# A change to a kernel

A Trainium2 kernel in Tile for eight cores. Each change is traced through the code before it is run; then its result is given, and at the end why.

## The inputs

From the reference program:

~~~python
D_MODEL = 1024
BATCH = 1
SEQ = 1024
DEPTH = 1
MEM_LEN = 256
CONV_CH = D_MODEL
CONV_K = 31
DIFF_HEADS = D_MODEL // 128
DIFF_HEAD_DIM = 64
DIFF_V_DIM = 2 * DIFF_HEAD_DIM
DIFF_WIDTH = DIFF_HEADS * DIFF_V_DIM
X_HEADS = 4
X_HEAD_DIM = D_MODEL // X_HEADS
X_WIDTH = X_HEADS * X_HEAD_DIM
N_BRANCH = 3
Q_BLOCK = 128
IN_SIZES = (
    2 * CONV_CH,
    CONV_CH,
    DIFF_WIDTH,
    DIFF_WIDTH,
    DIFF_WIDTH,
    DIFF_WIDTH,
    X_WIDTH,
    X_WIDTH,
    N_BRANCH * D_MODEL,
)
IN_COLS = sum(IN_SIZES)
IN_SPLITS = tuple(int(c) for c in np.cumsum(IN_SIZES)[:-1])
kernel_name = "hybrid_conformer_diffattn_memxattn_gated"
_drawn_inputs = setup_float32
def setup_float32(seed: int = 0) -> dict:
    key = jax.random.key(0)
    ks = jax.random.split(key, 24)
    f32 = jnp.float32
    L, D = DEPTH, D_MODEL
    def nrm(k, shape, scale):
        return jax.random.normal(k, shape, f32) * scale
    def gain(k, shape):
        return 1.0 + 0.05 * jax.random.normal(k, shape, f32)
    return {
        "x": jax.random.normal(ks[0], (BATCH, SEQ, D), f32),
        "mem": jax.random.normal(ks[1], (BATCH, MEM_LEN, D), f32),
        "norm_g": gain(ks[2], (L, D)),
        "mem_norm_g": gain(ks[3], (L, D)),
        "w_in": nrm(ks[4], (L, D, IN_COLS), D ** -0.5),
        "conv_dw": nrm(ks[5], (L, CONV_K, CONV_CH), CONV_K ** -0.5),
        "conv_dw_b": nrm(ks[6], (L, CONV_CH), 0.02),
        "conv_ln_g": gain(ks[7], (L, CONV_CH)),
        "conv_ln_b": nrm(ks[8], (L, CONV_CH), 0.02),
        "w_conv_proj": nrm(ks[9], (L, CONV_CH, D), CONV_CH ** -0.5),
        "diff_qn_g": gain(ks[10], (L, DIFF_HEAD_DIM)),
        "diff_kn_g": gain(ks[11], (L, DIFF_HEAD_DIM)),
        "lambda_q1": nrm(ks[12], (L, DIFF_HEAD_DIM), 0.1),
        "lambda_k1": nrm(ks[13], (L, DIFF_HEAD_DIM), 0.1),
        "lambda_q2": nrm(ks[14], (L, DIFF_HEAD_DIM), 0.1),
        "lambda_k2": nrm(ks[15], (L, DIFF_HEAD_DIM), 0.1),
        "diff_subln_g": gain(ks[16], (L, DIFF_V_DIM)),
        "w_diff_proj": nrm(ks[17], (L, DIFF_WIDTH, D), DIFF_WIDTH ** -0.5),
        "w_mem_kv": nrm(ks[18], (L, D, 2 * X_WIDTH), D ** -0.5),
        "x_qn_g": gain(ks[19], (L, X_HEAD_DIM)),
        "x_kn_g": gain(ks[20], (L, X_HEAD_DIM)),
        "w_x_proj": nrm(ks[21], (L, X_WIDTH, D), X_WIDTH ** -0.5),
        "w_out": nrm(ks[22], (L, D, D), D ** -0.5),
    }
def setup_float32(seed=0):
    import zlib
    import numpy as np
    out = dict(_drawn_inputs(seed))
    spreads = {}
    factors = {'mem_norm_g': 8.0,
     'conv_dw_b': 7.5,
     'conv_ln_g': 15.86,
     'conv_ln_b': 41.654,
     'diff_qn_g': 4.55,
     'diff_kn_g': 4.884,
     'lambda_q1': 3.276,
     'lambda_q2': 200.0,
     'diff_subln_g': 13.503,
     'x_qn_g': 8.0,
     'x_kn_g': 8.0}
    for name, (base, spread) in spreads.items():
        noise = np.random.default_rng([zlib.crc32(name.encode()), seed]).standard_normal(out[name].shape)
        drawn = base * np.exp(spread * noise) if base else spread * noise
        out[name] = __import__('jax').numpy.asarray(drawn.astype(out[name].dtype))
    for name, factor in factors.items():
        out[name] = (out[name] * factor).astype(out[name].dtype)
    return out
def setup_inputs():
    return {k: jnp.asarray(v).astype(jnp.bfloat16) for k, v in setup_float32(0).items()}
~~~

## The kernel

This version passes the check below.

~~~python
import numpy as np
import concourse.bass as bass
from concourse import mybir
from concourse.libnrt import PhysicalAddress, get_dma_mask_from_physical, logical_to_physical_core_id
BF = mybir.dt.bfloat16
F32 = mybir.dt.float32
H16 = mybir.dt.float16
AF = mybir.ActivationFunctionType
OP = mybir.AluOpType
AX = mybir.AxisListType
G8 = ("core_a", "core_b", "hbm")
GROUPS = [list(range(8))]
SET_N = "natural_log_exp_and_others"
SET_S = "silu_and_others"
SET_E = "exp_and_others"
def input_shard_spec():
    return {
        "conv_dw": (None, None, G8),
        "conv_dw_b": (None, G8),
    }
def gather_and_store(tc, cc, sems, oall, oact, store):
    for arm in tc.SwitchCoreId([mybir.EngineType.Pool, mybir.EngineType.SP], n=256):
        rank = arm.logical % 8
        phys = [logical_to_physical_core_id(arm.logical - rank + i, arm.node_id_4 & 1, trn_type="TRN2")
                for i in range(8)]
        pa = PhysicalAddress.from_phys(phys[0])
        masks = [get_dma_mask_from_physical(p, phys[0]) for p in phys]
        for n, sem in enumerate(sems):
            cc.remote_dma(oall[:, 1 - n // 2, n % 2, rank], oact[:, 1 - n // 2, n % 2], remote_sem=sem, pid=pa.pnc, routing_id=pa.rid,
                          dma_engine_mask=masks[rank])
        if rank == 0:
            for n, sem in enumerate(sems):
                cc.wait_inc(sem, sum(m.bit_count() for m in masks), acquire=[oall[:, 1 - n // 2, n % 2]])
                store(n)
def kernel(tc, ins, outs):
    nc = tc.nc
    out = outs[0]
    ds = bass.ds
    slopes = nc.inline_tensor(
        np.repeat((2.0 ** -np.arange(1, 9)).astype(np.float32)[:, None], 128, 1), name="slopes"
    )
    with (
        tc.sbuf_pool(name="persist", bufs=1) as P,
        tc.sbuf_pool(name="work", bufs=2) as W,
        tc.psum_pool(name="psum", bufs=1) as PS,
        tc.manual_schedule(),
    ):
        def mm(dt=F32):
            return PS.tile([128, 512] if dt == F32 else [128, 1024], dt, name="mm", tag="mm", bufs=3)
        def big(dt=F32):
            return PS.tile([128, 1024] if dt == F32 else [128, 2048], dt, name="s", tag="s", bufs=2)
        pid = nc.sync.partition_id()
        hoff = (pid // 2) * 256
        c128 = pid * 128
        pe_half = nc.tensor.partition_id() % 2
        hT = P.tile([128, 2, 8, 8, 64], H16, name="hT", tag="hT")
        cin = P.tile([128, 8, 2, 128], BF, name="cin")
        xin = P.tile([128, 8, 2, 64], BF, name="xin")
        din = P.tile([128, 2, 8, 64], BF, name="din")
        xo = P.tile([128, 1024], BF, name="xo", tag="xo")
        xrows = ins["x"][0].rearrange("(h t) f -> h t f", h=2)
        for h in range(2):
            nc.sync.dma_start(out=xo[64 * h:64 * h + 64], in_=xrows[h, ds(pid * 64, 64)])
        memn = P.tile([128, 2, 1024], BF, name="memn", tag="e4", bufs=2)
        nc.sync.dma_start(out=memn[:], in_=ins["mem"][0].rearrange("(b p) f -> p b f", p=128))
        win = ins["w_in"][0].rearrange("(k p) c -> p k c", p=128)
        wkv = ins["w_mem_kv"][0].rearrange("(k p) c -> p k c", p=128)
        def load_w(name, src, width=128):
            t = P.tile([128, 8, width], BF, name=name, tag=f"w{width}", bufs=7 if width == 128 else 4)
            nc.sync.dma_start(out=t[:], in_=src)
            return t
        wxk = load_w("wxk", wkv[:, :, ds(hoff, 256)], 256)
        wxv = load_w("wxv", wkv[:, :, ds(1024 + hoff, 256)], 256)
        wb = load_w("wb", win[:, :, ds(1024 + c128, 128)])
        slope = P.tile([128, 1], F32, name="slope")
        nc.sync.dma_start(out=slope[:], in_=slopes[ds(pid, 1), :].rearrange("a p -> p a"))
        ident = P.tile([128, 128], BF, name="ident")
        nc.gpsimd.memset(ident[:], 1.0)
        nc.gpsimd.affine_select(out=ident[:], in_=ident[:], compare_op=OP.is_equal, fill=0.0, base=0,
                                pattern=[[-1, 128]], channel_multiplier=1)
        idh = P.tile([128, 128], H16, name="idh")
        nc.gpsimd.tensor_copy(idh[:], ident[:])
        eps6 = P.tile([128, 1], F32, name="eps6")
        nc.gpsimd.memset(eps6[:], 1e-6)
        eps5 = P.tile([128, 1], F32, name="eps5")
        nc.gpsimd.memset(eps5[:], 1e-5)
        vec = P.tile([128, 72], F32, name="vec")
        cols = {}
        def col(key):
            return vec[:, cols[key][0]:cols[key][0] + cols[key][1]]
        def vrows(specs, base):
            n = sum(k for _, _, k, _ in specs)
            t = P.tile([n, 128], BF, name=f"vr{base}")
            r0 = 0
            for eng, key, k, srcs in specs:
                w = 128 // len(srcs)
                for j, src in enumerate(srcs):
                    eng.dma_start(out=t[r0:r0 + k, w * j:w * j + w], in_=src)
                cols[key] = (base + r0, k)
                r0 += k
            return t, n
        def vk(key):
            return [ins[key][0].rearrange("(k p) -> k p", p=128)]
        vrA, nA = vrows([(nc.scalar, "norm_g", 8, vk("norm_g")), (nc.scalar, "mem_norm_g", 8, vk("mem_norm_g")),
                         (nc.scalar, "x_kn_g", 2, vk("x_kn_g"))], 0)
        nc.scalar.preload_act_table_set(SET_N)
        vrB, nB = vrows([(nc.scalar, "conv_dw", 31, [ins["conv_dw"][0]]), (nc.scalar, "conv_dw_b", 1, vk("conv_dw_b")),
                         (nc.gpsimd, "conv_ln_g", 8, vk("conv_ln_g")), (nc.gpsimd, "conv_ln_b", 8, vk("conv_ln_b")),
                         (nc.gpsimd, "x_qn_g", 2, vk("x_qn_g")), (nc.gpsimd, "diff_subln_g", 1, vk("diff_subln_g")),
                         (nc.gpsimd, "diff_qn_g", 1, [ins["diff_qn_g"][:]] * 2),
                         (nc.gpsimd, "diff_kn_g", 1, [ins["diff_kn_g"][:]] * 2)], nA)
        o256 = P.tile([128, 128], BF, name="o256")
        nc.gpsimd.memset(o256[:], 1.0 / 256)
        ng, mg, xkg = col("norm_g"), col("mem_norm_g"), col("x_kn_g")
        def rstd(dst, src, scale, eps):
            nc.scalar.activation(dst, src, AF.Ln, bias=eps[:], scale=scale)
            nc.scalar.activation(dst, dst, AF.Exp, scale=-0.5)
        with tc.collective(
            replica_groups=GROUPS,
            shared_outs=[hT[:], cin[:], xin[:], din[:]],
            sems=7,
            stream="main",
        ) as cc:
            sems = list(cc.sems)
            def bcast(dst, src, cc=cc, sems=sems, **pat):
                s = sems.pop(0)
                inc = cc.remote_dma_broadcast_einops(dst, src, remote_sem=s, **pat)
                cc.wait_inc(s, inc, acquire=[dst])
            pv = mm(BF)
            nc.tensor.transpose(pv[:, 0:nA], vrA[:], ident[0:nA, 0:nA])
            nc.vector.tensor_copy(vec[:, 0:nA], pv[:, 0:nA])
            junk = P.tile([128, 1024], BF, name="junk", tag="vn")
            ss = P.tile([128, 1], F32, name="ss")
            xh = P.tile([128, 1024], H16, name="xh", tag="xh")
            hs = P.tile([128, 2, 8, 64], H16, name="hs", tag="hs")
            nc.vector.tensor_tensor_reduce(junk[:], xo[:], xo[:], 1.0, 0.0, OP.mult, OP.add, ss[:])
            rstd(ss[:], ss[:], 1.0 / 1024, eps6)
            nc.vector.tensor_scalar(xh[:], xo[:], ss[:], None, OP.mult)
            ph = mm(H16)
            for k in range(8):
                nc.tensor.transpose(ph[:, k * 128:(k + 1) * 128], xh[:, k * 128:(k + 1) * 128], idh[:])
            phv = ph[:].rearrange("p (k h t) -> p k h t", k=8, h=2)
            for h in range(2):
                nc.vector.tensor_tensor(hs[:, h], phv[:, :, h], ng.unsqueeze(2).broadcast_to([128, 8, 64]), OP.mult)
                bcast(hT[:, h], hs[:, h], repeat="R p k t -> S p R k t")
            hown = P.tile([128, 8, 2, 64], H16, name="hown")
            for h in range(2):
                nc.gpsimd.tensor_copy(hown[:, :, h], hs[:, h])
            hown = hown[:].rearrange("p k h t -> p k (h t)")
            wa = P.tile([128, 8, 128], BF, name="wa", tag="w128", bufs=7)
            nc.vector.memset(wa[:, 0, 0:1], 0.0)
            nc.sync.dma_start(out=wa[:], in_=win[:, :, ds(c128, 128)])
            wcg = load_w("wcg", win[:, :, ds(2048 + c128, 128)])
            wdg = load_w("wdg", win[:, :, ds(6144 + c128, 128)])
            wxg = load_w("wxg", win[:, :, ds(8192 + hoff, 256)], 256)
            wq = load_w("wq", win[:, :, ds(3072 + c128, 128)])
            wk = load_w("wk", win[:, :, ds(4096 + c128, 128)])
            wv = load_w("wv", win[:, :, ds(5120 + c128, 128)])
            wxq = load_w("wxq", win[:, :, ds(7168 + hoff, 256)], 256)
            xo2 = P.tile([128, 2, 512], BF, name="xo2", tag="xo")
            for h in range(2):
                for q in range(2):
                    nc.sync.dma_start(out=xo2[64 * q:64 * q + 64, h],
                                      in_=xrows[h, ds(pid * 64, 64), q * 512:q * 512 + 512])
            def load_big(src, n, tag="wbig", bufs=6):
                t = P.tile([128, 8, 512], BF, name="wbig", tag=tag, bufs=bufs)
                nc.sync.dma_start(out=t[:], in_=src[:, :, n * 512:(n + 1) * 512])
                return t
            wm = [[load_big(win[:, :, 9216 + 1024 * i:10240 + 1024 * i], n) for n in range(2)] for i in range(3)]
            wov = ins["w_out"][0].rearrange("(k p) c -> p k c", p=128)
            mh = P.tile([128, 2, 1024], H16, name="mh", tag="e4", bufs=2)
            mT = P.tile([128, 8, 256], H16, name="mT", tag="e4", bufs=2)
            mss = P.tile([128, 2], F32, name="mss")
            junk2 = P.tile([128, 1024], BF, name="junk2", tag="kT")
            for b in range(2):
                nc.scalar.activation(junk2[:], memn[:, b], AF.Square, accum_out=mss[:, b:b + 1])
            rstd(mss[:], mss[:], 1.0 / 1024, eps6)
            pm = big(H16)
            for b in range(2):
                nc.vector.tensor_scalar(mh[:, b], memn[:, b], mss[:, b:b + 1], None, OP.mult)
            for k in range(8):
                for b in range(2):
                    nc.tensor.transpose(pm[:, k * 256 + b * 128:k * 256 + (b + 1) * 128],
                                        mh[:, b, k * 128:(k + 1) * 128], idh[:])
            for k in range(8):
                src = pm[:, k * 256:(k + 1) * 256]
                if k % 2:
                    nc.vector.tensor_scalar(mT[:, k], src, mg[:, k:k + 1], None, OP.mult)
                else:
                    nc.scalar.activation(mT[:, k], src, AF.Copy, scale=mg[:, k:k + 1])
            xkT = P.tile([128, 2, 256], H16, name="xkT")
            xvn = P.tile([128, 2, 256], BF, name="xvn")
            xkr = W.tile([128, 512], F32, name="xkr", tag="sb")
            def mem_k():
                pk = mm()
                for d in range(2):
                    for k in range(8):
                        nc.tensor.matmul(pk[:, d * 256:(d + 1) * 256], lhsT=wxk[:, k, d * 128:(d + 1) * 128],
                                         rhs=mT[:, k], start=k == 0, stop=k == 7)
                nc.vector.tensor_copy(xkr[:], pk[:])
            def mem_v():
                pvv = mm()
                for b in range(2):
                    for k in range(8):
                        nc.tensor.matmul(pvv[:, b * 256:(b + 1) * 256], lhsT=mT[:, k, b * 128:(b + 1) * 128],
                                         rhs=wxv[:, k], start=k == 0, stop=k == 7)
                nc.vector.tensor_copy(xvn[:].rearrange("p a b -> p (a b)"), pvv[:])
            pv2 = mm(BF)
            nc.tensor.transpose(pv2[:, 0:nB], vrB[:], ident[0:nB, 0:nB])
            nc.vector.tensor_copy(vec[:, nA:nA + nB], pv2[:, 0:nB])
            cb, lng, lnb, kg = col("conv_dw_b"), col("conv_ln_g"), col("conv_ln_b"), col("diff_kn_g")
            xqg = P.tile([128, 2], F32, name="xqg")
            sg, qg = P.tile([128, 1], F32, name="sg"), P.tile([128, 1], F32, name="qg")
            dwb = P.tile([128, 31], F32, name="dwb")
            cb2 = P.tile([128, 2], F32, name="cb2")
            for rr_ in range(2):
                for cc_ in range(2):
                    nc.vector.tensor_copy(cb2[64 * cc_:64 * cc_ + 64, rr_:rr_ + 1], cb[64 * rr_:64 * rr_ + 64, :])
            nc.vector.tensor_scalar(dwb[:], col("conv_dw"), 0.5, None, OP.mult)
            nc.vector.tensor_scalar(qg[:], col("diff_qn_g"), -0.125, None, OP.mult)
            nc.vector.tensor_scalar(xqg[:], col("x_qn_g"), 1.0 / 16, None, OP.mult)
            nc.vector.tensor_scalar(sg[:], col("diff_subln_g"), 0.8, None, OP.mult)
            u = P.tile([128, 30 + 1024], BF, name="u")
            nc.gpsimd.memset(u[:, 0:30], 0.0)
            bo = P.tile([128, 128], BF, name="bo")
            nc.gpsimd.memset(bo[:], 0.0)
            nc.gpsimd.memset(bo[0:64, 0:64], 1.0 / 64)
            nc.gpsimd.memset(bo[64:128, 64:128], 1.0 / 64)
            mhalf = P.tile([128, 8], F32, name="mhalf")
            nc.gpsimd.memset(mhalf[:], -0.5)
            o1k = P.tile([128, 128], BF, name="o1k")
            nc.gpsimd.memset(o1k[:], 1.0 / 1024)
            lam4 = P.tile([128, 4, 64], BF, name="lam4")
            for i, nm in enumerate(("lambda_q1", "lambda_k1", "lambda_q2", "lambda_k2")):
                nc.gpsimd.dma_start(out=lam4[:, i], in_=ins[nm][0].partition_broadcast(128))
            diagw = P.tile([128, 32, 128], BF, name="diagw", tag="diagw")
            for k in range(31):
                nc.gpsimd.tensor_scalar(diagw[:, k], ident[:], dwb[:, k:k + 1], 1.0, OP.mult, OP.mult)
            biasT = P.tile([128, 1024], F32, name="biasT")
            nc.gpsimd.iota(biasT[:], pattern=[[-1, 1024]], base=896, channel_multiplier=1,
                           allow_small_or_imprecise_dtypes=True)
            nc.gpsimd.tensor_scalar(biasT[:], biasT[:], slope[:], 0.0, OP.mult, OP.add)
            nc.gpsimd.affine_select(out=biasT[:], in_=biasT[:], compare_op=OP.is_ge, fill=1e30, base=896,
                                    pattern=[[-1, 1024]], channel_multiplier=1)
            wp = {}
            wo = [load_w(f"wo{n}", wov[:, :, n * 256:(n + 1) * 256], 256) for n in range(4)]
            for key, n in (("w_diff_proj", 0), ("w_x_proj", 0), ("w_x_proj", 1), ("w_conv_proj", 0), ("w_conv_proj", 1),
                           ("w_diff_proj", 1)):
                wp[key, n] = load_big(ins[key][0].rearrange("(k p) c -> p k c", p=128), n,
                                      *(("diagw", 1) if (key, n) == ("w_diff_proj", 0) else ()))
            def proj(w, h, ps):
                for k in range(8):
                    nc.tensor.matmul(ps, lhsT=w[:, k], rhs=hT[:, h, :, k, :], start=k == 0, stop=k == 7)
                return ps
            nc.scalar.preload_act_table_set(SET_S)
            cpk = P.tile([128, 8, 2, 128], BF, name="cpk")
            cpv = cpk[:].rearrange("p s c (h t) -> p s c h t", h=2)
            dgs = P.tile([128, 1024], BF, name="dgs")
            xgs = P.tile([128, 2, 512], BF, name="xgs")
            ths = []
            for h in range(2):
                ps = proj(wb, h, mm()[:])
                th = W.tile([128, 512], BF, name="th", tag="g", bufs=2)
                nc.scalar.activation(th[:], ps, AF.Tanh, scale=0.5)
                ths.append(th)
                (mem_k, mem_v)[h]()
            for h in range(2):
                ps = proj(wa, h, mm()[:])
                nc.vector.scalar_tensor_tensor(u[:, 30 + h * 512:30 + (h + 1) * 512], ths[h][:], 1.0, ps, OP.add, OP.mult)
            for h in range(2):
                ps = proj(wcg, h, mm()[:])
                nc.scalar.activation(cpv[:, :, 1, h, :], ps.rearrange("p (s t) -> p s t", s=8), AF.Silu)
            for h in range(2):
                ps = proj(wdg, h, mm()[:])
                nc.scalar.activation(dgs[:, h * 512:(h + 1) * 512], ps, AF.Silu)
            def xproj(w, d, ps, k0=0, k1=8):
                for k in range(k0, k1):
                    nc.tensor.matmul(ps, lhsT=w[:, k, d * 128:(d + 1) * 128],
                                     rhs=hT[:, ds(pe_half, 1), :, k, :].rearrange("p a r t -> p (a r) t"),
                                     start=k == 0, stop=k == 7)
                return ps
            for d in range(2):
                ps = xproj(wxg, d, mm()[:])
                nc.scalar.activation(xgs[:, d], ps, AF.Silu)
            nc.scalar.preload_act_table_set(SET_N)
            xqT = P.tile([128, 2, 512], H16, name="xqT", tag="xqT")
            xqp = {}
            def xq_part(d):
                xqp[d] = xproj(wxq, d, mm()[:])
                sq = W.tile([128, 512], BF, name="sq")
                nc.scalar.activation(sq[:], xqp[d], AF.Square)
                xqp["sq", d] = sq
            def xq_norm(part):
                if part == 0:
                    xqp["pn"] = PS.tile([128, 512], F32, name="po", tag="po", bufs=1)
                    for d in range(2):
                        nc.tensor.matmul(xqp["pn"][:], lhsT=o256[:], rhs=xqp["sq", d][:], start=d == 0, stop=d == 1)
                    xqp["rr"] = W.tile([128, 512], F32, name="rr")
                    rstd(xqp["rr"][:], xqp["pn"][:], 1.0, eps6)
                else:
                    for d in range(2):
                        nc.vector.scalar_tensor_tensor(xqT[:, d], xqp[d], xqg[:, d:d + 1], xqp["rr"][:],
                                                       OP.mult, OP.mult)
            def xk_norm(part):
                if part == 0:
                    for d in range(2):
                        sq = W.tile([128, 512], BF, name="sq")
                        nc.scalar.activation(sq[:, :256], xkr[:, d * 256:(d + 1) * 256], AF.Square)
                        xqp["k", d] = sq
                elif part == 1:
                    xqp["kn"] = PS.tile([128, 512], F32, name="po", tag="po", bufs=1)
                    for d in range(2):
                        nc.tensor.matmul(xqp["kn"][:, :256], lhsT=o256[:], rhs=xqp["k", d][:, :256],
                                         start=d == 0, stop=d == 1)
                    rr = W.tile([128, 512], F32, name="rr")
                    rstd(rr[:, :256], xqp["kn"][:, :256], 1.0, eps6)
                    for d in range(2):
                        nc.vector.scalar_tensor_tensor(xkT[:, d], xkr[:, d * 256:(d + 1) * 256], xkg[:, d:d + 1],
                                                       rr[:, :256], OP.mult, OP.mult)
            xact = P.tile([128, 8, 2, 64], BF, name="xact", tag="hs")
            pT = P.tile([128, 2, 512], BF, name="pT", tag="pT")
            mst = {}
            def mem_S(b2):
                ps = mm()
                mx = W.tile([128, 2], F32, name="mx")
                l = W.tile([128, 2], F32, name="l")
                r = W.tile([128, 2], F32, name="r")
                pe = W.tile([128, 2, 256], BF, name="pe")
                pd = W.tile([128, 2, 128], BF, name="pd")
                for bb in range(2):
                    b = 2 * b2 + bb
                    for d in range(2):
                        nc.tensor.matmul(ps[:, bb * 256:(bb + 1) * 256], lhsT=xqT[:, d, b * 128:(b + 1) * 128],
                                         rhs=xkT[:, d], start=d == 0, stop=d == 1)
                nc.vector.tensor_reduce(mx[:], ps[:].rearrange("p (a b) -> p a b", a=2), AX.X, OP.max, negate=True)
                for bb in range(2):
                    nc.scalar.activation(pe[:, bb], ps[:, bb * 256:(bb + 1) * 256], AF.Exp,
                                         bias=mx[:, bb:bb + 1], accum_out=l[:, bb:bb + 1])
                nc.vector.reciprocal(r[:], l[:])
                for bb in range(2):
                    nc.vector.tensor_scalar(pd[:, bb], ident[:], r[:, bb:bb + 1], None, OP.mult)
                mst[b2] = (pe, pd)
            def mem_P(b2):
                pe, pd = mst[b2]
                pt = mm()
                for bb in range(2):
                    for kb in range(2):
                        nc.tensor.matmul(pt[:, kb * 256 + bb * 128:kb * 256 + (bb + 1) * 128],
                                         lhsT=pe[:, bb, kb * 128:(kb + 1) * 128], rhs=pd[:, bb],
                                         start=True, stop=True)
                nc.scalar.activation(pT[:, :, b2 * 256:(b2 + 1) * 256],
                                     pt[:].rearrange("p (a b) -> p a b", a=2), AF.Copy)
            def mem_V():
                for d in range(2):
                    ps = mm()
                    for kb in range(2):
                        nc.tensor.matmul(ps[:], lhsT=xvn[:, kb, d * 128:(d + 1) * 128], rhs=pT[:, kb],
                                         start=kb == 0, stop=kb == 1)
                    nc.vector.tensor_tensor(xact[:, :, d, :], ps[:].rearrange("p (s t) -> p s t", s=8),
                                            xgs[:, d].rearrange("p (s t) -> p s t", s=8), OP.mult)
                bcast(xin[:], xact[:], rearrange="R p S d t -> S p R d t")
                x_gather()
            xiv = P.tile([128, 8, 128], BF, name="xiv", tag="pT")
            def x_gather():
                for h in range(2):
                    nc.gpsimd.tensor_copy(
                        xiv[:].rearrange("p (j d) (h t) -> p j d h t", d=2, h=2)[:, :, :, h],
                        xin[:].rearrange("p (j h) d t -> p j h d t", h=2)[:, :, h])
            xk_norm(0)
            xq_part(0)
            xq_part(1)
            pc = [big() for _ in range(2)]
            hooks = {1: [lambda: xk_norm(1)], 4: [lambda: xq_norm(0), lambda: xq_norm(1)],
                     20: [lambda: mem_S(0)], 23: [lambda: mem_S(1)]}
            for k in range(31):
                for f in hooks.get(k, []):
                    f()
                for hc in range(2):
                    for ht in range(2):
                        ch, tp = slice(64 * hc, 64 * hc + 64), slice(64 * ht, 64 * ht + 64)
                        nc.tensor.matmul(pc[hc][tp, 0:512], lhsT=diagw[ch, k, ch],
                                         rhs=u[ch, ht * 512 + k:ht * 512 + k + 512],
                                         start=k == 0, stop=k == 30)
            for hc in range(2):
                for ht in range(2):
                    ch, tp = slice(64 * hc, 64 * hc + 64), slice(64 * ht, 64 * ht + 64)
                    src = pc[hc][tp, 0:512].rearrange("p (s t) -> p s t", s=8)
                    if hc == 0:
                        nc.scalar.activation(cpv[ch, :, 0, ht, :], src, AF.Identity, bias=cb2[tp, hc:hc + 1])
                    else:
                        nc.vector.tensor_scalar(cpv[ch, :, 0, ht, :], src, cb2[tp, hc:hc + 1], None, OP.add)
            bcast(cin[:], cpk[:], rearrange="R p S c t -> S p R c t")
            lj = P.tile([128, 64], F32, name="lj")
            ld = P.tile([128, 2], F32, name="ld")
            for i in range(2):
                nc.vector.tensor_tensor_reduce(lj[:], lam4[:, 2 * i], lam4[:, 2 * i + 1], 1.0, 0.0, OP.mult, OP.add,
                                               ld[:, i:i + 1])
            nc.scalar.activation(ld[:], ld[:], AF.Exp)
            nlam = P.tile([128, 1], F32, name="nlam")
            nc.vector.tensor_tensor(nlam[:], ld[:, 1:2], ld[:, 0:1], OP.subtract)
            nc.vector.tensor_scalar(nlam[:], nlam[:], -0.2, None, OP.add)
            kT = P.tile([128, 1024], H16, name="kT", tag="kT")
            qT = P.tile([128, 1024], H16, name="qT", tag="qT")
            vn = P.tile([128, 8, 128], BF, name="vn", tag="vn")
            sqs = {}
            def qk_a(w, h, ps):
                proj(w, h, ps)
                sq = W.tile([128, 512], BF, name="sq")
                nc.scalar.activation(sq[:], ps, AF.Square)
                return sq
            def qk_b(isq, h, ps, sq):
                sl = slice(h * 512, (h + 1) * 512)
                pn = PS.tile([128, 512], F32, name="po", tag="po", bufs=1)
                nc.tensor.matmul(pn[:], lhsT=bo[:], rhs=sq[:], start=True, stop=True)
                rr = W.tile([128, 512], F32, name="rr")
                rstd(rr[:], pn[:], 1.0, eps6)
                dst, g = (qT, qg[:]) if isq else (kT, kg)
                nc.vector.scalar_tensor_tensor(dst[:, sl], ps, g, rr[:], OP.mult, OP.mult)
            def v_a(hv):
                ps = proj(wv, hv, mm()[:])
                vt = W.tile([128, 512], BF, name="sq")
                nc.scalar.activation(vt[:], ps, AF.Copy)
                return vt
            def v_b(hv, vt):
                pt = mm(BF)
                for b in range(4):
                    nc.tensor.transpose(pt[:, b * 128:(b + 1) * 128], vt[:, b * 128:(b + 1) * 128], ident[:])
                nc.vector.tensor_copy(vn[:, 4 * hv:4 * hv + 4].rearrange("p a b -> p (a b)"), pt[:, 0:512])
            cact = P.tile([128, 8, 128], BF, name="cact", tag="xqT")
            c1 = P.tile([128, 8, 128], F32, name="c1", tag="e4", bufs=2)
            cq = P.tile([128, 8, 128], BF, name="cq", tag="xh")
            yt = P.tile([128, 2, 512], F32, name="yt", tag="yt")
            czg = yt[:].rearrange("p a (k t) -> p (a k) t", t=128)
            lst = P.tile([128, 3, 128], F32, name="lst")
            def ln_a():
                nc.scalar.activation(cq[:], cin[:, :, 0], AF.Square)
            def ln_b():
                ps = mm()
                for r in range(8):
                    nc.tensor.matmul(ps[:, 0:128], lhsT=o1k[:], rhs=cin[:, r, 0], start=r == 0, stop=r == 7)
                for r in range(8):
                    nc.tensor.matmul(ps[:, 128:256], lhsT=o1k[:], rhs=cq[:, r], start=r == 0, stop=r == 7)
                nc.vector.tensor_copy(lst[:, 0], ps[:, 0:128])
                nc.vector.tensor_tensor(lst[:, 1], lst[:, 0], lst[:, 0], OP.mult)
                nc.vector.tensor_tensor(lst[:, 1], ps[:, 128:256], lst[:, 1], OP.subtract)
                nc.vector.tensor_scalar(lst[:, 1], lst[:, 1], 0.0, None, OP.max)
                rstd(lst[:, 1], lst[:, 1], 1.0, eps5)
                g = nc.gpsimd
                g.tensor_tensor(c1[:], cin[:, :, 0], lst[:, 0:1].broadcast_to([128, 8, 128]), OP.subtract)
                g.tensor_tensor(c1[:], c1[:], lst[:, 1:2].broadcast_to([128, 8, 128]), OP.mult)
                g.tensor_tensor(c1[:], c1[:], lng.unsqueeze(2).broadcast_to([128, 8, 128]), OP.mult)
                g.tensor_tensor(c1[:], c1[:], lnb.unsqueeze(2).broadcast_to([128, 8, 128]), OP.add)
                g.tensor_scalar(cin[:, :, 1], cin[:, :, 1], 0.5, 0.0, OP.mult, OP.add)
                g.tensor_tensor(czg, c1[:], cin[:, :, 1], OP.mult)
            def conv_act(part):
                if part == 0:
                    nc.scalar.activation(c1[:], c1[:], AF.Tanh, scale=0.5)
                else:
                    nc.vector.scalar_tensor_tensor(cact[:], c1[:], 1.0, czg, OP.add, OP.mult)
            todo = [(wk, False, 0, lambda: big()[:, 0:512]), (wk, False, 1, lambda: big()[:, 0:512]),
                    (wq, True, 1, lambda: mm()[:]), (wq, True, 0, lambda: mm()[:])]
            extra = [lambda: mem_P(0), lambda: mem_P(1), lambda: None, lambda: None]
            prev = None
            for (w, isq, h, alloc), f in zip(todo, extra):
                ps = alloc()
                sq = qk_a(w, h, ps)
                if prev:
                    qk_b(*prev)
                prev = (isq, h, ps, sq)
                f()
            ln_a()
            qk_b(*prev)
            vt0 = v_a(0)
            ln_b()
            nc.scalar.preload_act_table_set(SET_E)
            mraw = P.tile([128, 3, 2, 512], BF, name="mraw")
            mps = {}
            def tok_mm(ps, act, w, h, part):
                for k in range(4 * part, 4 * part + 4):
                    for n in range(2):
                        nc.tensor.matmul(ps[64 * n:64 * n + 64, :], lhsT=act[:, k, 64 * h:64 * h + 64], rhs=w[n][:, k],
                                         start=k == 0, stop=k == 7)
            def merge(i, h, part):
                if part == 0:
                    mps[i, h] = mm()
                tok_mm(mps[i, h], hown, wm[i], h, part)
                if part == 1:
                    nc.scalar.activation(mraw[:, i, h], mps[i, h][:], AF.Tanh, scale=0.5)
            dact = P.tile([128, 2, 8, 64], BF, name="dact")
            ops_ = [None]
            st = {}
            SEQ = [[7], [6], [5], [4], [3, 2], [1, 0]]
            def spans(g):
                c, o = 0, []
                for b in SEQ[g]:
                    o.append((b, c, 128 * (b + 1)))
                    c += 128 * (b + 1)
                return o
            def att_S(g):
                pss = [big(), big()]
                for b, c0, nk in spans(g):
                    for c in range(0, nk, 512):
                        n = min(512, nk - c)
                        for m in range(2):
                            p = slice(64 * m, 64 * m + 64)
                            nc.tensor.matmul(pss[m][:, c0 + c:c0 + c + n], lhsT=qT[p, b * 128:(b + 1) * 128],
                                             rhs=kT[p, c:c + n], start=True, stop=True)
                st[g] = {"ps": pss}
            def att_X(g, m):
                s = st[g]
                nb = len(SEQ[g])
                if m == 0:
                    s["l"] = W.tile([128, 2, nb], F32, name="al")
                mn = W.tile([128, nb], F32, name="mn")
                sb = W.tile([128, 1024], F32, name="sb", tag="sb")
                pb = s[m] = W.tile([128, 1024], BF, name=f"pb{m}")
                for j, (b, c, nk) in enumerate(spans(g)):
                    nc.vector.tensor_tensor_reduce(sb[:, c:c + nk], s["ps"][m][:, c:c + nk], biasT[:, 1024 - nk:],
                                                   1.0, 3e38, OP.add, OP.min, mn[:, j:j + 1])
                for j, (b, c, nk) in enumerate(spans(g)):
                    nc.scalar.activation(pb[:, c:c + nk], sb[:, c:c + nk], AF.Exp, scale=-1.0, bias=mn[:, j:j + 1],
                                         accum_out=s["l"][:, m, j:j + 1])
            def att_B(g):
                s = st[g]
                nb = len(SEQ[g])
                r = W.tile([128, 2, nb], F32, name="ar")
                nc.vector.reciprocal(r[:], s["l"][:])
                nc.vector.tensor_scalar(r[:, 1], r[:, 1], nlam[:], None, OP.mult)
                a = s["a"] = W.tile([128, 1024], BF, name="t2")
                for j, (b, c, nk) in enumerate(spans(g)):
                    nc.vector.tensor_scalar(a[:, c:c + nk], s[1][:, c:c + nk], r[:, 1, j:j + 1], None, OP.mult)
                    nc.vector.scalar_tensor_tensor(a[:, c:c + nk], s[0][:, c:c + nk], r[:, 0, j:j + 1], a[:, c:c + nk],
                                                   OP.mult, OP.add)
            def att_C(g):
                a = st[g]["a"]
                pt = mm(BF)
                n = sum(b + 1 for b in SEQ[g])
                for j in range(n):
                    nc.tensor.transpose(pt[:, j * 128:(j + 1) * 128], a[:, j * 128:(j + 1) * 128], ident[:])
                aT = st[g]["aT"] = W.tile([128, 8, 128], BF, name="aT")
                nc.scalar.activation(aT[:, :n], pt[:, :128 * n].rearrange("p (j q) -> p j q", q=128), AF.Copy)
            def att_D(g):
                aT = st[g]["aT"]
                if g == 0:
                    ops_[0] = PS.tile([128, 512], F32, name="po", tag="po", bufs=1)
                if g > 3:
                    ops_[0] = big()
                po = ops_[0]
                for b, c, nk in spans(g):
                    for j in range(b + 1):
                        nc.tensor.matmul(po[:, (b % 4) * 128:(b % 4 + 1) * 128], lhsT=aT[:, c // 128 + j],
                                         rhs=vn[:, j], start=j == 0, stop=j == b)
            nst = {}
            nss = P.tile([128, 8], F32, name="nss")
            njk = P.tile([128, 128], BF, name="njk")
            osb = P.tile([128, 8, 128], BF, name="osb")
            def att_N(b0, b1, part):
                h, n = b0 // 4, (b1 - b0) * 128
                c0 = (b0 % 4) * 128
                if part == 0:
                    po = nst[b0] = ops_[0]
                    for b in range(b0, b1):
                        c = (b % 4) * 128
                        nc.scalar.activation(njk[:], po[:, c:c + 128], AF.Square, accum_out=nss[:, b:b + 1])
                    nc.vector.tensor_scalar(nss[:, b0:b1], nss[:, b0:b1], 1.0 / 128, 1e-6, OP.mult, OP.add)
                    nc.gpsimd.tensor_tensor(nss[:, b0:b1], nss[:, b0:b1], mhalf[:, b0:b1], OP.pow)
                elif part == 1:
                    po = nst[b0]
                    nc.vector.tensor_tensor(osb[:, b0:b1], po[:, c0:c0 + n].rearrange("p (b v) -> p b v", v=128),
                                            nss[:, b0:b1].unsqueeze(2).broadcast_to([128, b1 - b0, 128]), OP.mult)
                else:
                    pt = mm(BF)
                    for b in range(b0, b1):
                        c = (b - b0) * 128
                        nc.tensor.transpose(pt[:, c:c + 128], osb[:, b], ident[:])
                    s0 = (b0 % 4) * 2
                    s1 = s0 + n // 64
                    nc.vector.scalar_tensor_tensor(
                        dact[:, h, s0:s1, :], pt[:, 0:n].rearrange("p (s t) -> p s t", t=64), sg[:],
                        dgs[:, b0 * 128:b1 * 128].rearrange("p (s t) -> p s t", t=64), OP.mult, OP.mult)
            def d_send(h):
                bcast(din[:, h], dact[:, h], rearrange="R p S t -> S p R t")
            acts = {"w_conv_proj": cact, "w_x_proj": xiv, "w_diff_proj": None}
            pps = {}
            yb = P.tile([128, 2, 512], BF, name="yb", tag="kT")
            yd = W.tile([128, 2, 512], F32, name="yd", tag="sb")
            ya = P.tile([128, 2, 512], F32, name="ya", tag="e4", bufs=2)
            def pproj(key, h, part):
                if part == 0:
                    pps[key, h] = mm()
                ps, w = pps[key, h], [wp[key, n] for n in range(2)]
                if key == "w_diff_proj":
                    for k in range(4 * part, 4 * part + 4):
                        for n in range(2):
                            nc.tensor.matmul(ps[64 * n:64 * n + 64, :], lhsT=din[:, h, k], rhs=w[n][:, k],
                                             start=k == 0, stop=k == 7)
                else:
                    tok_mm(ps, acts[key], w, h, part)
                if part == 0:
                    return
                if key == "w_x_proj":
                    gated(ya[:, h], 2, h, ps[:])
                elif key == "w_conv_proj":
                    gated(yt[:, h], 0, h, ps[:])
                    nc.gpsimd.tensor_tensor(ya[:, h], ya[:, h], yt[:, h], OP.add)
                else:
                    for e in range(2):
                        c = slice(256 * e, 256 * e + 256)
                        nc.vector.scalar_tensor_tensor(yd[:, h, c], mraw[:, 1, h, c], 1.0, ps[:, c], OP.add, OP.mult)
                        nc.vector.tensor_tensor(yb[:, h, c], ya[:, h, c], yd[:, h, c], OP.add)
            def gated(dst, i, h, src):
                nc.vector.scalar_tensor_tensor(dst, mraw[:, i, h], 1.0, src, OP.add, OP.mult)
            yT = P.tile([128, 2, 8, 64], BF, name="yT", tag="qT")
            def out_T(h):
                ytv = yT[:, h].rearrange("p (n j) t -> p j n t", n=2)
                pt = mm(BF)
                for j in range(4):
                    nc.tensor.transpose(pt[:, j * 128:(j + 1) * 128], yb[:, h, j * 128:(j + 1) * 128], ident[:])
                for e in range(2):
                    nc.scalar.activation(ytv[:, 2 * e:2 * e + 2],
                                         pt[:, 256 * e:256 * e + 256].rearrange("p (j n t) -> p j n t", j=2, n=2), AF.Copy)
            oact = P.tile([128, 2, 2, 256], BF, name="oact", tag="vn")
            def out_mm(h, e):
                ps = mm()
                for k in (0, 1, 4, 5, 2, 3, 6, 7):
                    for q in range(2):
                        nc.tensor.matmul(ps[64 * q:64 * q + 64, 0:256], lhsT=yT[:, h, k], rhs=wo[2 * q + e][:, k],
                                         start=k == 0, stop=k == 7)
                nc.vector.scalar_tensor_tensor(oact[:, h, e], ps[:, 0:256], 0.5, xo2[:, h, e * 256:e * 256 + 256],
                                               OP.mult, OP.add)
            L = lambda f, *a: (lambda: f(*a))
            def merge_q(i, n):
                return [L(merge, i, n, part) for part in range(2)]
            att_S(0)
            vt1 = v_a(1)
            mem_V()
            M = [[merge_q(a, n) for n in range(2)] for a in range(3)]
            X = [[L(pproj, "w_x_proj", n, part) for part in range(2)] for n in range(2)]
            C = [[L(pproj, "w_conv_proj", n, part) for part in range(2)] for n in range(2)]
            fill = {
                (0, "m"): [L(v_b, 0, vt0)], (0, 0): [L(v_b, 1, vt1)] + M[0][0],
                (1, 0): M[0][1], (1, 1): M[1][0][:1],
                (2, 0): M[1][0][1:], (2, 1): M[1][1][:1],
                (3, 0): [L(conv_act, 0)] + M[1][1][1:], (3, 1): [L(conv_act, 1)] + M[2][1],
                (4, 0): M[2][0], (4, 1): X[1][:1],
            }
            for i in range(5):
                att_X(i, 0)
                for f in fill.get((i, "m"), []):
                    f()
                att_X(i, 1)
                for f in fill.get((i, 0), []):
                    f()
                if i > 1:
                    att_C(i - 2)
                att_S(i + 1)
                if i > 0:
                    att_B(i - 1)
                for f in fill.get((i, 1), []):
                    f()
                if i > 1:
                    att_D(i - 2)
            att_X(5, 0)
            att_X(5, 1)
            X[1][1]()
            att_C(3)
            att_B(4)
            X[0][0]()
            att_D(3)
            att_N(4, 8, 0)
            att_B(5)
            att_C(4)
            X[0][1]()
            att_N(4, 8, 1)
            att_D(4)
            att_N(2, 4, 0)
            att_C(5)
            att_N(4, 8, 2)
            d_send(1)
            C[1][0]()
            att_D(5)
            att_N(0, 2, 0)
            att_N(2, 4, 1)
            att_N(2, 4, 2)
            C[1][1]()
            att_N(0, 2, 1)
            att_N(0, 2, 2)
            d_send(0)
            C[0][0]()
            C[0][1]()
            for h in (1, 0):
                pproj("w_diff_proj", h, 0)
                pproj("w_diff_proj", h, 1)
                out_T(h)
                for e in range(2):
                    out_mm(h, e)
        oall = P.tile([128, 2, 2, 8, 256], BF, name="oall", tag="hT")
        outv = out[0].rearrange("(h r t) f -> h t r f", h=2, r=8)
        with tc.collective(replica_groups=GROUPS, shared_outs=[oall[:]], sems=4, stream="outs") as cc2:
            sems2 = list(cc2.sems)
            def store(n):
                h, e = 1 - n // 2, n % 2
                for q in range(2):
                    c = q * 512 + e * 256
                    nc.sync.dma_start(out=outv[h, :, :, c:c + 256], in_=oall[64 * q:64 * q + 64, h, e])
            gather_and_store(tc, cc2, sems2, oall, oact, store)
~~~

## The check

Each version is built for the chip and then run in the instruction-level simulator with its race detector on. The run must end, and the outputs must be finite and agree with the reference within bounds. A version can fail by a data race, a semaphore race, a deadlock, NaN or inf, wrong values, a read of memory that it has not written, or a refusal by the build. The simulator fills memory that was never written with NaN and refuses most reads of bytes that still belong to an earlier tile. Tile gives a tile its slot at its first write; tiles of one tag take their slots in the order in which the code first writes them, while other ready work may be reordered; a deadlock over slots is found when the kernel is built.

## Change 1, to the kernel above

~~~diff
--- before.py
+++ after.py
@@ -226,8 +226,6 @@
             nc.gpsimd.memset(bo[:], 0.0)
             nc.gpsimd.memset(bo[0:64, 0:64], 1.0 / 64)
             nc.gpsimd.memset(bo[64:128, 64:128], 1.0 / 64)
-            mhalf = P.tile([128, 8], F32, name="mhalf")
-            nc.gpsimd.memset(mhalf[:], -0.5)
             o1k = P.tile([128, 128], BF, name="o1k")
             nc.gpsimd.memset(o1k[:], 1.0 / 1024)
             lam4 = P.tile([128, 4, 64], BF, name="lam4")
@@ -526,17 +524,31 @@
                 r = W.tile([128, 2, nb], F32, name="ar")
                 nc.vector.reciprocal(r[:], s["l"][:])
                 nc.vector.tensor_scalar(r[:, 1], r[:, 1], nlam[:], None, OP.mult)
+                if g > 3:
+                    dg = s["dg"] = W.tile([128, 2, nb, 128], BF, name="dg", tag="pe")
+                    for m in range(2):
+                        for j in range(nb):
+                            nc.vector.tensor_scalar(dg[:, m, j], ident[:], r[:, m, j:j + 1], None, OP.mult)
+                    return
                 a = s["a"] = W.tile([128, 1024], BF, name="t2")
                 for j, (b, c, nk) in enumerate(spans(g)):
                     nc.vector.tensor_scalar(a[:, c:c + nk], s[1][:, c:c + nk], r[:, 1, j:j + 1], None, OP.mult)
                     nc.vector.scalar_tensor_tensor(a[:, c:c + nk], s[0][:, c:c + nk], r[:, 0, j:j + 1], a[:, c:c + nk],
                                                    OP.mult, OP.add)
             def att_C(g):
-                a = st[g]["a"]
-                pt = mm(BF)
                 n = sum(b + 1 for b in SEQ[g])
-                for j in range(n):
-                    nc.tensor.transpose(pt[:, j * 128:(j + 1) * 128], a[:, j * 128:(j + 1) * 128], ident[:])
+                if g > 3:
+                    pt = big()
+                    for j, (b, c, nk) in enumerate(spans(g)):
+                        for k in range(c, c + nk, 128):
+                            for m in range(2):
+                                nc.tensor.matmul(pt[:, k:k + 128], lhsT=st[g][m][:, k:k + 128],
+                                                 rhs=st[g]["dg"][:, m, j], start=m == 0, stop=m == 1)
+                else:
+                    a = st[g]["a"]
+                    pt = mm(BF)
+                    for j in range(n):
+                        nc.tensor.transpose(pt[:, j * 128:(j + 1) * 128], a[:, j * 128:(j + 1) * 128], ident[:])
                 aT = st[g]["aT"] = W.tile([128, 8, 128], BF, name="aT")
                 nc.scalar.activation(aT[:, :n], pt[:, :128 * n].rearrange("p (j q) -> p j q", q=128), AF.Copy)
             def att_D(g):
@@ -544,7 +556,7 @@
                 if g == 0:
                     ops_[0] = PS.tile([128, 512], F32, name="po", tag="po", bufs=1)
                 if g > 3:
-                    ops_[0] = big()
+                    ops_[0] = mm()
                 po = ops_[0]
                 for b, c, nk in spans(g):
                     for j in range(b + 1):
@@ -562,8 +574,7 @@
                     for b in range(b0, b1):
                         c = (b % 4) * 128
                         nc.scalar.activation(njk[:], po[:, c:c + 128], AF.Square, accum_out=nss[:, b:b + 1])
-                    nc.vector.tensor_scalar(nss[:, b0:b1], nss[:, b0:b1], 1.0 / 128, 1e-6, OP.mult, OP.add)
-                    nc.gpsimd.tensor_tensor(nss[:, b0:b1], nss[:, b0:b1], mhalf[:, b0:b1], OP.pow)
+                    rstd(nss[:, b0:b1], nss[:, b0:b1], 1.0 / 128, eps6)
                 elif part == 1:
                     po = nst[b0]
                     nc.vector.tensor_tensor(osb[:, b0:b1], po[:, c0:c0 + n].rearrange("p (b v) -> p b v", v=128),
@@ -596,8 +607,8 @@
                                              start=k == 0, stop=k == 7)
                 else:
                     tok_mm(ps, acts[key], w, h, part)
-                if part == 0:
-                    return
+            def pgate(key, h):
+                ps = pps[key, h]
                 if key == "w_x_proj":
                     gated(ya[:, h], 2, h, ps[:])
                 elif key == "w_conv_proj":
@@ -663,34 +674,41 @@
             att_X(5, 0)
             att_X(5, 1)
             X[1][1]()
+            att_B(4)
+            att_B(5)
+            pgate("w_x_proj", 1)
             att_C(3)
-            att_B(4)
             X[0][0]()
             att_D(3)
+            nc.scalar.preload_act_table_set(SET_N)
             att_N(4, 8, 0)
-            att_B(5)
             att_C(4)
+            att_C(5)
             X[0][1]()
+            att_D(4)
             att_N(4, 8, 1)
-            att_D(4)
             att_N(2, 4, 0)
-            att_C(5)
+            att_D(5)
+            att_N(0, 2, 0)
+            pgate("w_x_proj", 0)
+            C[1][0]()
             att_N(4, 8, 2)
             d_send(1)
-            C[1][0]()
-            att_D(5)
-            att_N(0, 2, 0)
             att_N(2, 4, 1)
+            att_N(0, 2, 1)
             att_N(2, 4, 2)
-            C[1][1]()
-            att_N(0, 2, 1)
             att_N(0, 2, 2)
             d_send(0)
+            C[1][1]()
+            pgate("w_conv_proj", 1)
             C[0][0]()
             C[0][1]()
+            pgate("w_conv_proj", 0)
             for h in (1, 0):
                 pproj("w_diff_proj", h, 0)
                 pproj("w_diff_proj", h, 1)
+                pgate("w_diff_proj", h)
+            for h in (1, 0):
                 out_T(h)
                 for e in range(2):
                     out_mm(h, e)
~~~

### Trace

1. The diff, in order.
 - `mhalf` and its memset go (one SBUF tile, read only by `att_N`).
 - `att_B`, g > 3: writes `dg` [128,2,nb,128] BF, tag "pe", and returns before `a`.
 - `att_C`, g > 3: matmuls of `st[g][m]` against `dg` into `big()`, tag "s" (2 slots of 2 banks).
 - `att_D`, g > 3: output moves from `big()` to `mm()`, tag "mm" (3 slots of 1 bank).
 - `att_N` part 0: the DVE scale and gpsimd pow become `rstd`.
 - `pproj` loses its gating tail, which becomes `pgate(key, h)`.
 - The tail is reordered, with a `SET_N` preload and split loops over h.

2. `mhalf`: its only reader was the removed `OP.pow` line, so no name dangles. `rstd` runs Ln with `bias=eps[:]`, `scale=1.0 / 128`, then Exp with scale -0.5: (ss/128 + 1e-6)^-0.5, the same value. Its input columns `nss[:, b0:b1]` are written by the `accum_out` of the Squares just before, on ACT, and Tile tracks that dependency. Ln and Exp share the set that the preload names; the Trainium skill's ScalarE page lists `natural_log_exp_and_others` as holding both. The last Tanh (`merge(2,0)`, at fill (4,0)) comes before it. Closed.

3. `dg`: who holds tag "pe"? `mem_S(0)` and `mem_S(1)` wrote two tiles [128,2,256] BF, 1024 B each, last read in `mem_P`. `dg` with nb = 2 is 2·2·128·2 = 1024 B, so the slot does not grow. dg(4) and dg(5) take the two slots. Each `dg[:, m, j]` is `ident` times the column `r[:, m, j:j+1]`, all of it written before `att_C` reads it. Closed.

4. `att_C(4)`: is the product the transposed map? `lhsT=st[g][m][:, k:k+128]` is [query, key] and rhs is a query diagonal, so out[key, query] = p·r, summed over m with start at m = 0. Spans for [3,2] are (3,0,512), (2,512,384): k = 0, 128, ..., 768, seven blocks, n = 7. For [1,0]: k = 0, 128, 256, with j = 0, 0, 1, and n = 3. Each 128-column group finishes before the next start. The PSUM page says a start clears bits and not data, so finished neighbours in the bank survive. F32 [128,1024] is 2 banks and each block lies in one. Rounding r to BF is of the order of the old BF rounding of `a`. Values hold.

5. Tag "s": `att_S(5)` takes both slots and `att_X(5, 0)`, `att_X(5, 1)` read them out first. `att_C(4)` and `att_C(5)` then take one each. `pb0`/`pb1` (2 slots) hold g = 4 and 5 until `att_C`; nothing writes a sixth. `aT` (2 slots): `att_C(4)` takes aT(2)'s, read by `att_D(2)` in the loop; `att_C(5)` takes aT(3)'s, read by `att_D(3)`. All of that order is fine.

6. `pgate` ordering: `pgate("w_x_proj", 1)` and `("w_x_proj", 0)` write `ya` before `pgate("w_conv_proj", h)` adds into it, and both precede `pgate("w_diff_proj", h)`. Both parts of each projection run before its gate. `yb`, `yd` and `yT` hold both halves, so the split of the final loop loses nothing. `d_send(1)` still follows `att_N(4, 8, 2)`; `d_send(0)` follows both other parts 2. The semaphore order of the broadcasts is unchanged.

7. Tag "mm", 3 slots, in first-write order through the new tail: x1 (`X[1][0]`), pt of `att_C(3)`, x0 (`X[0][0]`), D4, D5, conv1 (`C[1][0]`), pt of `att_N(4, 8, 2)`, and so on.
 - `pgate("w_x_proj", 1)` frees x1; the ACT Copy into aT frees pt(3).
 - `att_D(4)`: D4 takes a free slot. Live: x0, D4.
 - `att_D(5)`: D5 takes the other. Live: x0, D4, D5.
 - `pgate("w_x_proj", 0)` frees x0. Live: D4, D5.
 - `C[1][0]()`: conv1 takes it. Live: D4, D5, conv1. Full.
 - `att_N(4, 8, 2)`: `pt = mm(BF)`, a fourth tile.

8. Which readers release those three? D4 is `nst[2]`, last read by the `tensor_tensor` of `att_N(2, 4, 1)`. D5 is `nst[0]`, last read in `att_N(0, 2, 1)`. conv1 is last read in `pgate("w_conv_proj", 1)`. In the code all three come after `att_N(4, 8, 2)`. Part 0 of `att_N` on D4 and D5 has run, but it does not end their lives.

9. Can a later release still serve an earlier wait? The kernel has such a case: `wo0` waits for `wxk`, whose matmuls are written later. There the waiter is a DMA on the sync queue and the release is on PE, so neither queue blocks the other. Here PE waits for a slot at the transposes of `att_N(4, 8, 2)`. DVE has the `scalar_tensor_tensor` into `dact[:, 1, ...]`, which reads that pt, and behind it the `tensor_tensor` that frees D4. The Trainium skill's PSUM page calls the VectorE queue strict FIFO. In written order the chain is: PE transposes wait for D4's slot; the freeing DVE op sits behind the DVE op that needs those transposes. That is a closed cycle.

10. Could other order open it? The `tensor_tensor` of `att_N(2, 4, 1)` has its own inputs ready (`nss[:, 2:4]`, D4), so a scheduler that lifted it over the `scalar_tensor_tensor` would free a slot. The kernel opens with `tc.manual_schedule()`, which points to each engine keeping the written order; the printed lines do not show what that call allows. Before the change D4 and D5 lay in tag "s", so conv1 and pt had "mm" nearly to themselves; the move in `att_D` creates the fourth live tile.

11. After that point: pt(2..4), pt(0..2), conv0, diff1, diff0 and the output tiles each find a slot once D4, D5 and conv1 go, so this is the only place where the count passes three.

12. Weighing: the arithmetic, the set switch, tag "pe", tag "s" and the gating order all hold. The fault is the slot demand of step 7, four live "mm" tiles in three slots with the release behind its own waiter on DVE. With written order kept it is certain, and it would be found at the build as a deadlock over slots; only reordering on DVE would let the version through. The forecast is a deadlock.

Verdict before the run: it deadlocks (chance of passing: 22 in 100).

### Result

The version deadlocked.

~~~text
concourse.bass_interp.DeadlockException: Deadlock detected!
Tile mm_1305 (needed by I-1306, InstMatmult from kernel.py::586) is waiting for a slot of tag 'mm' (without tag= or offset=, a tile's tag is its name) of pool 'psum' (bufs=3); all of that tag's slots are held by mm_1274, mm_1287, mm_1296.
If the tiles on a line above must be live at the same time, raise bufs= for their tag or give some of them another tag.
Core 0, ins I-1307, InstMatmult from kernel.py::586 deadlocked waiting for instruction I-1306, InstMatmult from kernel.py::586 to start in instruction I-1307
Core 0, ins I-1308, InstMatmult from kernel.py::586 deadlocked waiting for instruction I-1307, InstMatmult from kernel.py::586 to start in instruction I-1308
Core 0, ins I-1310, InstTensorScalarPtr from kernel.py::589 deadlocked waiting for instruction I-1306, InstMatmult from kernel.py::586 to complete in instruction I-1310
Core 0, ins I-1310, InstTensorScalarPtr from kernel.py::589 deadlocked waiting for instruction I-1307, InstMatmult from kernel.py::586 to complete in instruction I-1310
Core 0, ins I-1310, InstTensorScalarPtr from kernel.py::589 deadlocked waiting for instruction 
~~~

## Trying a fix

Steps 7 and 8 found this. `mm_1305` is the `pt` of `att_N(4, 8, 2)`; holders `mm_1274`, `mm_1287`, `mm_1296` match D4, D5, conv1. I-1310 is its VectorE reader. A repair must put D4's last read, `att_N(2, 4, 1)`, ahead of that part.

~~~diff
--- before.py
+++ after.py
@@ -693,7 +693,7 @@
             pgate("w_x_proj", 0)
             C[1][0]()
+            att_N(2, 4, 1)
             att_N(4, 8, 2)
             d_send(1)
-            att_N(2, 4, 1)
             att_N(0, 2, 1)
             att_N(2, 4, 2)
~~~

D4's last read now precedes the VectorE op that needs `pt`, and its inputs come from earlier matmuls and `rstd`. `pt` takes D4's slot beside D5 and conv1: three tiles. Its own reader and `att_N(0, 2, 1)` then free slots for the next transposes. No tile is added. What remains is a value fault that the deadlock hid, in the bfloat16 diagonals or the Ln of `nss`; both looked sound, so passing is likely. Chance of passing: 87 in 100.

The patched version passed the check.

The run confirms that reading D4 ahead of the `pt` reader cures the fault for the check; the patched version was not run on a chip. "A repair must put D4's last read" first is too strong: by the code, writing `C[1][0]()` after `att_N(4, 8, 2)` would also leave three live tiles. The move keeps the whole change, but the `dact` write that `d_send(1)` needs now stands behind one more VectorE read.

## Why change 1 failed

The message shows that a tile waits while all slots of its tag are held. So at least one holder must be able to be released without anything that itself waits for the waiting tile. Here the last readers of D4, D5 and conv1 all stand on VectorE behind I-1310, the reader of the waiting tile. In the original kernel D4 and D5 used `big()`, and `C[1][0]()` came after `att_N(4, 8, 2)`, which kept "mm" below its limit.

On a chip. The build stops while the instructions are being ordered, so no program exists and nothing reaches a chip.

The trace in hindsight. Step 7 decided it, and step 8 names the right releases. Step 10 credits only the move in `att_D`; the earlier `C[1][0]()` is needed too, since D4, D5 and pt alone make three. Step 10 also left open what `tc.manual_schedule()` allows; the result settles that no reordering on VectorE opened the cycle. Step 5 miscounts in "nothing writes a sixth": `pb0` and `pb1` are each written six times, for g = 0 to 5, and it is a seventh that never comes; its conclusion stands. Steps 2 to 6, on the `rstd` values, tags "pe" and "s" and the gating order, concern lines that the patched version keeps, and it passes.

To carry over. When a change moves tiles to another tag or reorders code that uses a tag, list the live tiles of that tag at each first write. Where they fill the slots, check that at least one of them can be released without waiting, through its inputs or through the order on its engine, for the tile that needs the slot.
